# A change to a kernel

A Trainium2 kernel in raw Bass. Each change is traced through the code before it is run; then its result is given, and at the end why.

## The inputs

From the reference program:

~~~python
D_MODEL = 1024
BATCH = 1
SEQ = 128
DEPTH = 2
DEC_BATCH = 1
DEC_SEQ = 512
PAST_LEN = 128
GRID_W = 64
N_BRANCH = 4
BR_W = 256
MLA_H = 4
MLA_NOPE = 64
MLA_ROPE = 32
MLA_V = 64
MLA_Q_LORA = 256
MLA_KV_LORA = 128
GDN_H = 4
GDN_DK = 64
GDN_DV = 64
GDN_CHUNK = 64
SHORT_K = 3
HY_W = 256
HY_BANDS = 16
HY_EMB = 1 + 2 * HY_BANDS
HY_FH = 64
HY_SLOW_DECAY = math.log(1e-2) / 1.5
HY_FAST_DECAY = math.log(1e-2) / 0.3
DA_H = 4
DA_DK = 32
DA_DV = 64
D_FF = 4 * D_MODEL
ROPE_BASE = 10000.0
Q_BLOCK = 128
EPS = 1e-6
IN_SPLITS = (MLA_Q_LORA, MLA_KV_LORA, MLA_ROPE,
             GDN_H * GDN_DK, GDN_H * GDN_DK, GDN_H * GDN_DV, GDN_H * GDN_DV, 2 * GDN_H, 2 * GDN_H,
             3 * HY_W,
             DA_H * 2 * DA_DK, DA_H * 2 * DA_DK, DA_H * DA_DV,
             N_BRANCH * D_MODEL)
kernel_name = 'hybrid_diffusion_prefix_trunk'
~~~

The reference program's inputs, by name, type and shape:

~~~text
x_prompt: float32 [1, 128, 1024]
x_sample: float32 [1, 512, 1024]
cache_mla_ckv: float32 [1, 2, 128, 128]
cache_mla_kpe: float32 [1, 2, 128, 32]
cache_diff_k: float32 [1, 2, 128, 4, 2, 32]
cache_diff_v: float32 [1, 2, 128, 4, 64]
state_gdn: float32 [1, 2, 2, 4, 64, 64]
c: float32 [1, 1024]
c_ctx: float32 [1024]
w_ada: float32 [2, 1024, 6144]
b_ada: float32 [2, 6144]
norm_mix_w: float32 [2, 1024]
norm_mlp_w: float32 [2, 1024]
w_in: float32 [2, 1024, 7088]
mla_q_norm_w: float32 [2, 256]
mla_w_uq: float32 [2, 256, 384]
mla_kv_norm_w: float32 [2, 128]
mla_w_ukv: float32 [2, 128, 512]
gdn_conv_w: float32 [2, 3, 768]
gdn_a_log: float32 [2, 2, 4]
gdn_dt_bias: float32 [2, 2, 4]
gdn_norm_w: float32 [2, 64]
hy_conv_w: float32 [2, 3, 768]
hy_conv_b: float32 [2, 768]
hy_f_w1: float32 [2, 33, 64]
hy_f_b1: float32 [2, 64]
hy_f_w2: float32 [2, 64, 64]
hy_f_b2: float32 [2, 64]
hy_f_w3: float32 [2, 64, 512]
hy_f_freq: float32 [2, 64]
hy_d: float32 [2, 256]
da_lq1: float32 [2, 32]
da_lk1: float32 [2, 32]
da_lq2: float32 [2, 32]
da_lk2: float32 [2, 32]
da_norm_w: float32 [2, 64]
w_branch: float32 [2, 4, 256, 1024]
w_out: float32 [2, 1024, 1024]
mlp_w1: float32 [2, 1024, 4096]
mlp_w2: float32 [2, 4096, 1024]
final_norm_w: float32 [1024]
~~~

## The kernel

This version passes the check below. Parts that the changes do not touch are left out, as marked.

~~~python
import math
from contextlib import ExitStack
import numpy as np
import concourse.bass as bass
from concourse import mybir
F32 = mybir.dt.float32
F32R = mybir.dt.float32r
ALU = mybir.AluOpType
ACT = mybir.ActivationFunctionType
AX = mybir.AxisListType
P = 128
D = 1024
KC = D // P
DEPTH = 2
LAT, CTX = 512, 128
T = LAT + CTX
NT = T // P
SEGS = ((0, LAT), (LAT, T))
HALF = T // 2
# ... lines 20 to 24 left out
RING = 4
N_EARLY, N_LATE = 16, 32
N_ADA = N_EARLY + N_LATE
N_WIN, N_GATE, N_OUT = 24, 32, 8
GROUPS = 4
N_GROUP = 2 * KC + N_EARLY // GROUPS
# ... lines 31 to 36 left out
B_MLP = B_OUT + N_OUT
N_BLOCKS = B_MLP + GROUPS * N_GROUP
PER_SLOT = N_BLOCKS // RING
def mlp_at(q):
    return B_MLP + q + (q + 2) // 4
# ... lines 42 to 44 left out
W_GATE, W_OUT, W_MLP = N_WIN, N_WIN + N_GATE, N_WIN + N_GATE + N_OUT
CV = LAT + CTX + 2
PAD = CV + 2
# ... lines 48 to 67 left out
QUART = LAT // 2
DFT, DFT_W = layout([("ce", 2 * 2 * QUART), ("co", 2 * 2 * QUART), ("ci", 2 * 2 * QUART), ("csp", 2 * CTX), ("win", NT * 512), ("z", T)])
# ... lines 70 to 76 stand in the diff
        self.sem, self.per_layer, self.base, self.unit = sem, per_layer, base, unit
    def nth(self, l, n):
        return self.sem, (l * self.per_layer + (self.base + n)) * self.unit
class Chain:
    def __init__(self, eng, sem, per_layer):
        self.eng, self.sem, self.per_layer, self.n, self.l = eng, sem, per_layer, 0, 0
    def link(self, ins):
        ins.then_inc(self.sem, 1)
        self.n += 1
        self.eng.wait_ge(self.sem, self.l * self.per_layer + self.n)
def trunk(nc, ins, outs, links):
    ctx = ExitStack()
    with ctx:
        def sb(name, shape):
            return ctx.enter_context(nc.sbuf_tensor(name, shape, F32))
        def signal(name, per_layer, base=0, unit=1):
            return Signal(ctx.enter_context(nc.semaphore(name)), per_layer, base, unit)
        def sbr(name, shape):
            return ctx.enter_context(nc.sbuf_tensor(name, shape, F32R))
        h_high = sbr("h_high", [P, KC, T])
        stage = sb("stage", [P, 2, PAD])
        mod = sb("mod", [P, 48, 2])
        mod_a = sb("mod_a", [P, 2, KC, 2])
        rows_kept = sb("rows_kept", [P, 2, P])
        ab_raw = rows_kept.rearrange("p c n -> p (c n)")[:, 0:NT * 16]
        gt_half = sb("gt_half", [P, KC, 2])
        cond = sb("cond_s", [P, KC, 2])
# ... lines 104 to 109 stand in the diff
        w_proj = sbr("w_proj_high", [P, 2, P])
        x_kept = nc.dram_tensor("x_kept", [P, KC, T], F32, kind="Internal").ap()
        ARENA = 22016
        with ExitStack() as mixer:
            h = mixer.enter_context(nc.sbuf_tensor("h_norm", [P, KC, T], F32))
            arena = mixer.enter_context(nc.sbuf_tensor("arena", [P, ARENA], F32))
            ring = mixer.enter_context(nc.sbuf_tensor("w_ring", [P, RING, 10, P], F32))
            par = mixer.enter_context(nc.sbuf_tensor("par", [P, PAR_W], F32))
            con = mixer.enter_context(nc.sbuf_tensor("con", [P, CON_W], F32))
            bout = mixer.enter_context(nc.sbuf_tensor("bout", [P, 4, 2, T], F32))
        FLOW = ARENA - 3 * KC * T - 4 * KC * P
        h_low = sbr("h_low", [P, KC, T])
        z_high = sbr("z_high", [P, KC, T])
        z_low = sbr("z_low", [P, KC, T])
        flow = sb("flow", [P, FLOW])
        w_high = sbr("w_high", [P, 2, KC, P])
        w_low = sbr("w_low", [P, 2, KC, P])
        x = sb("x_res", [P, KC, T])
        W_END = ARENA - KC * T
        ring_low = sbr("w_ring_low", [P, RING, 10, P])
# ... lines 130 to 135 stand in the diff
            a, w = PAR[name]
            return par[rows, a:a + w]
        def c_(name, rows=slice(0, P)):
            a, w = CON[name]
            return con[rows, a:a + w]
# ... lines 141 to 157 left out
        dft = cv(DFT_W)
# ... lines 159 to 172 left out
        def table(name):
            a, w = DFT[name]
            return dft[:, a:a + w]
        ce, co, ci = (table(n).rearrange("p (k c f) -> p k c f", k=2, c=2) for n in ("ce", "co", "ci"))
# ... lines 177 to 182 stand in the diff
        hspec = dft[:, at_win:at_win + 2048].rearrange("p (f s c n) -> p f s c n", f=2, s=2, c=2)
# ... lines 184 to 251 left out
        hid_sq = tg
# ... lines 253 to 257 left out
        ring_in = [signal(f"ring_in{j}", PER_SLOT, N_EARLY // RING, 16) for j in range(RING)]
# ... lines 259 to 264 stand in the diff
        mod_ready = signal("mod_ready", 2)
        residual = signal("residual_added", 40, 1)
        x_squared = signal("x_squared", 16)
# ... lines 268 to 276 stand in the diff
        filt_arg = signal("filt_arg", 2)
# ... lines 278 to 380 left out
        gate_act = signal("gate_act", N_GATE)
# ... lines 382 to 393 stand in the diff
        hid_ready = signal("hid_ready", 32)
# ... lines 395 to 398 left out
# ... lines 399 to 404 stand in the diff
            return psA[:, 0:2, :] if f == 0 else psD[:, 1].rearrange("p (b n) -> p b n", b=2)
# ... lines 406 to 434 left out
        def late_at(b, i):
            return psD[:, b, 960 + 2 * i:962 + 2 * i]
        def dense_banks(b):
# ... lines 438 to 443 stand in the diff
        block = ctx.enter_context(nc.Block())
        @block.sync
        def _(sp):
            sp.dma_start(cond[:], ins["cond"]).then_inc(cond_in.sem, 16)
            sp.dma_start(con[:, 0:CON_FIRST], ins["const"][:, 0:CON_FIRST]).then_inc(const_in.sem, 16)
# ... lines 449 to 479 left out
        def _(pool):
# ... lines 481 to 487 left out
            def low_part(l, n, slot, more=0):
                pool.wait_ge(w_high_in.sem, l * N_SPLIT + more + (n + 1))
                g.tensor_tensor(w_low[:, n % 2], ring[:, slot, 0:KC, :], w_high[:, n % 2].bitcast(F32),
                                ALU.subtract).then_inc(w_low_in.sem, 1)
            def projection_low(l, i):
                pool.wait_ge(*proj_high_in.nth(l, i + 1))
                at = 2 * i % RING
# ... lines 495 to 506 stand in the diff
# ... lines 507 to 646 left out
        def _(pe):
            mm = nc.tensor.matmul
            def split_part(out, par_, k, w_, x_, first=False, final=False):
                for s in range(2):
                    last = mm(out[:, s, 0:HALF], w_[:, par_, k, :], x_[:, k, s * HALF:(s + 1) * HALF], start=first,
                              stop=final)
                return last
# ... lines 654 to 670 left out
            def landed(l, place, turns=0):
                j = place % RING
                pe.wait_ge(ring_in[j].sem, (l * PER_SLOT + turns + ((N_EARLY + place) // RING + 1)) * 16)
# ... lines 674 to 682 left out
            def first_norm_sum():
                for c in range(KC):
                    pe.wait_ge(*x_squared.nth(0, c + 1))
                    for a, b in SEGS:
# ... lines 687 to 730 stand in the diff
                pe.nop().then_inc(block_done.sem, 1)
            def gate_input_rows(l):
                for part, src in enumerate((h_high, h_low)):
# ... lines 734 to 744 left out
            def hyena(l):
                flat = psA[0:64, 2:4, :].rearrange("p b n -> p (b n)")
                def windowed(tiles):
                    for t in tiles:
                        if t in (2, 3):
# ... lines 750 to 756 stand in the diff
                for a, b in SEGS:
# ... lines 758 to 1353 left out
            def mlp_group(l, g, start=False):
                def early(j):
                    landed(l, early_at(j), g * (N_GROUP // RING))
                    rows_of(psA[:, 1, 0:P], early_at(j) % RING, j, PACK).then_inc(block_done.sem, 1)
                def turn_early(j):
                    if j == PACK - 1:
                        turn_rows(l, psA[:, 0, bass.ds(g * (2 * PACK), 2 * PACK)], N_LATE, PACK, g)
# ... lines 1361 to 1369 stand in the diff
                    else:
                        pe.wait_ge(hid_relu.sem, l * 32 + g * 8 + (j - 1))
                    dense_split(dense_banks(j % 2), j % 2, h_high, h_low, (w_low_in.sem, weights_at(j)))
                    if j % 4 == 1:
                        early(j // 4)
                    if j % 4 == 2:
                        turn_early(j // 4)
                for m in range(KC):
                    pe.wait_ge(w_high_in.sem, weights_at(KC + m))
                    if m < 2:
                        pe.wait_ge(hid_relu.sem, l * 32 + g * 8 + (7 + m))
                    else:
                        pe.wait_ge(residual.sem, l * 40 + g * 8 + (1 + 8 + m - 1))
                    dense_split(dense_banks(m % 2), m % 2, z_high, z_low, (w_low_in.sem, weights_at(KC + m)),
                                (lambda k: (hid_ready.sem, l * 32 + g * 8 + (k + 1))) if m == 0 else None)
                    if m % 4 == 1:
                        early(2 + m // 4)
                    if m % 4 == 2:
                        turn_early(2 + m // 4)
# ... lines 1389 to 1403 left out
            for l in range(DEPTH):
# ... lines 1405 to 1410 left out
                mla(l)
# ... lines 1412 to 1422 stand in the diff
            chain = Chain(act, act_chain.sem, links[1])
            def evac(l, n, dst):
                act.wait_ge(*block_done.nth(l, n + 1))
                a(halves(dst), dense_banks(n % 2)[:, :, 0:HALF], ACT.Copy).then_inc(dense_out.sem, 1)
            def evac_apart(l, n, lat, ctx_):
                act.wait_ge(*block_done.nth(l, n + 1))
                src = dense_banks(n % 2)
                a(lat[:, 0:HALF], src[:, 0, 0:HALF], ACT.Copy)
                a(lat[:, HALF:LAT], src[:, 1, 0:LAT - HALF], ACT.Copy)
                a(ctx_, src[:, 1, LAT - HALF:HALF], ACT.Copy).then_inc(dense_out.sem, 1)
            def win_high(l, n):
                high_part(l, n, n)
# ... lines 1435 to 1442 stand in the diff
                act.wait_ge(ring_in[j].sem, (l * PER_SLOT + turns + ((N_EARLY + place) // RING + 1)) * 16)
                act.wait_ge(block_done.sem, l * N_BLOCKS + turns * RING + (RING + N_EARLY + place - back + 1))
                a(w_high[:, n % 2], ring[:, j, 0:KC, :], ACT.Copy).then_inc(w_high_in.sem, 1)
# ... lines 1446 to 1481 stand in the diff
# ... lines 1482 to 1512 left out
                def square(c):
                    act.wait_ge(*g_silu.nth(l, c + 1))
                    a(rn[:, c], qkv[:, c], ACT.Square).then_inc(qk_sq.sem, 1)
# ... lines 1516 to 1745 left out
            def mlp_high(l, q, g):
                high_part(l, mlp_at(q), W_MLP + q, g * (N_GROUP // RING), 2 if q < 2 else mlp_at(q) - mlp_at(q - 2))
            def mlp_group(l, g, made, at_end=False):
                for q in range(made, 1):
                    mlp_high(l, q, g)
# ... lines 1751 to 1772 stand in the diff
            act.wait_ge(cond_in.sem, 16)
            a(cond_t[:], cond[:], ACT.Tanh, scale=0.5).then_inc(cond_tanh.sem, 1)
# ... lines 1775 to 1786 stand in the diff
# ... lines 1787 to 1789 left out
# ... lines 1790 to 1803 stand in the diff
            v = nc.vector
            chain = Chain(dve, dve_chain.sem, links[0])
            link = chain.link
            def norm_scale(which, name):
                return v.scalar_tensor_tensor(out=mod_a[:, which], in0=mod[:, which * 24 + 8:which * 24 + 16],
# ... lines 1809 to 1836 stand in the diff
                i = n % 6
                if bias is None:
                    link(v.tensor_scalar(dst, st[:, 1:1 + CV], w[:, 3 * i + 1:3 * i + 2], None, ALU.mult))
# ... lines 1840 to 1857 left out
            def hyena(l):
                w, bias = p_("hcw"), p_("hcb")
                r = slice(0, 64)
                flat = psA[0:64, 2:4, :].rearrange("p b n -> p (b n)")[:, 0:T]
                def windowed(tiles):
                    for t in tiles:
# ... lines 1864 to 1866 left out
# ... lines 1867 to 1873 stand in the diff
                        sin_arg(l, 2, flat, p_("hb2", r), r)
# ... lines 1875 to 1880 stand in the diff
# ... lines 1881 to 2309 left out
            def mla(l):
# ... lines 2311 to 2331 left out
                for n in range(4):
                    dve.wait_ge(*d_rot_ps.nth(l, n + 1))
                    dst = (d_q if n < 2 else d_k)[:, n % 2, 0:LAT]
# ... lines 2335 to 2337 left out
                for n in range(5):
                    dve.wait_ge(*rot_ps.nth(l, n + 1))
                    dst = m_q[64:96, n - 1, 0:LAT] if n else kpe[64:96, 0:LAT]
# ... lines 2341 to 2353 left out
            def merge(l):
                for i in range(N_FLOW, N_GATE):
# ... lines 2356 to 2360 left out
                    v.scalar_tensor_tensor(out=halves(mt), in0=halves(tg[:, b]), scalar=1.0, in1=ps, op0=ALU.add, op1=ALU.mult)\
                        .then_inc(proj_used.sem, 1)
                    dve.wait_ge(*proj_used.nth(l, i + 1))
# ... lines 2364 to 2371 stand in the diff
                TAIL = (N_GATE - N_FLOW) // 2
# ... lines 2373 to 2380 left out
                norm_scale(1, "nmlp").then_inc(mod_ready.sem, 1)
                dve.wait_ge(*mod_ready.nth(l, 2))
            def sum_squares(l, c, at_end):
                n = at_end * (KC - 2) + c
# ... lines 2385 to 2391 stand in the diff
                        sum_squares(l, m - 1, 0)
# ... lines 2393 to 2398 stand in the diff
                mlp_group(l, GROUPS - 1, True)
            def mlp_group(l, g, at_end):
                def keep_early(j):
                    dve.wait_ge(block_done.sem,
                                l * N_BLOCKS + g * N_GROUP + (RING + N_EARLY + early_at(j) + 1))
                    keep_rows(psA[:, 1, 0:P], N_LATE)
                for j in range(KC):
                    dve.wait_ge(hid_square.sem, l * 32 + g * 8 + (j + 1))
                    v.tensor_copy(z_high[:, j], hid_sq[:, j % 2]).then_inc(hid_high.sem, 1)
                    dve.wait_ge(hid_high.sem, l * 32 + g * 8 + (j + 1))
                    v.tensor_tensor(z_low[:, j], hid_sq[:, j % 2], z_high[:, j].bitcast(F32), ALU.subtract)\
                        .then_inc(hid_ready.sem, 1)
# ... lines 2411 to 2421 stand in the diff
            v.scalar_tensor_tensor(out=cond_t[:], in0=cond_t[:], scalar=1.0, in1=cond[:], op0=ALU.add, op1=ALU.mult)\
                .then_inc(first_rows_in.sem, 1)
            dve.wait_ge(first_rows_in.sem, 1)
            v.tensor_scalar(cond_pad[:, :, 2 * PACK - 2:2 * PACK], cond_t[:], 0.5, None, ALU.mult).then_inc(residual.sem, 1)
            for i in range(N_EARLY // RING):
                dve.wait_ge(block_done.sem, RING + (i + 1) * RING)
                v.tensor_copy(first_rows[:, i * P:(i + 1) * P], psA[:, i, 0:P]).then_inc(first_rows_in.sem, 1)
# ... lines 2429 to 2439 stand in the diff
                dve.wait_ge(*turned_ps.nth(l, 0))
                link(v.tensor_tensor(mod[:, 0:16], psA[:, 0, 0:32].rearrange("p (m s) -> p m s", s=2),
# ... lines 2442 to 2448 stand in the diff
                mla(l)
# ... lines 2450 to 2459 stand in the diff
        "w_mlp": (DEPTH, GROUPS * 2 * KC, P, KC * P), "par": (DEPTH, P, PAR_W), "dft": (P, DFT_W)}
# ... lines 2461 to 2464 left out
    def put(dst, table, name, value, rows=slice(0, P)):
# ... lines 2466 to 2497 left out
    dft = np.zeros((P, DFT_W), np.float32)
    f = np.arange(QUART)
    halves = {}
    for name, n in (("ce", np.arange(0, LAT, 2)), ("co", np.arange(1, LAT, 2))):
        a = 2 * np.pi * ((n[:, None] * f[None]) % (2 * LAT)) / (2 * LAT)
        halves[name] = np.stack([np.cos(a), np.sin(a)], 1)
# ... lines 2504 to 2529 left out
    con, dft = constants()
# ... lines 2531 to 2596 left out
def build(nc):
    ins = {k: nc.dram_tensor(f"in_{k}", s, F32, kind="ExternalInput").ap() for k, s in SPEC.items()}
    outs = {k: nc.dram_tensor(f"out_{k}", s, F32, kind="ExternalOutput").ap() for k, s in OUTS.items()}
# ... lines 2600 to 2609 left out
    st = r["out_state"].reshape(DEPTH, 2, 64, 2, 2, 64).transpose(0, 3, 4, 1, 2, 5)
# ... lines 2611 to 2614 left out
~~~

## The check

Each version is built for the chip and then run in the instruction-level simulator with its race detector on. The run must end, and the outputs must be finite and agree with the reference within bounds. A version can fail by a data race, a semaphore race, a deadlock, NaN or inf, wrong values, a read of memory that it has not written, or a refusal by the build. The simulator fills memory that was never written with NaN and refuses most reads of bytes that still belong to an earlier tile.

## Change 1, to the kernel above

~~~diff
--- before.py
+++ after.py
@@ -70,7 +70,7 @@
 TWO_PI_HI = 6.28125
 TWO_PI_LO = 2 * math.pi - TWO_PI_HI
 ROUND = 12582912.0
-DVE_LINKS = 227
+DVE_LINKS = 235
 ACT_LINKS = 7
 class Signal:
     def __init__(self, sem, per_layer, base=0, unit=1):
@@ -104,6 +104,7 @@
         cond_pad = sb("cond_pad", [P, KC, 32 + 2 * (PACK - 1)])
         cond_t = sb("cond_t", [P, KC, 2])
         rs = sb("rs", [P, T])
+        shift_s = sb("shift_of_two_blocks", [P, 2, 2])
         lam_s = sb("lam_s", [P, 72])
         att_s = sb("att_s", [P, 240])
         q_pad_odd = sb("q_pad_odd", [P, 4, P])
@@ -130,6 +131,7 @@
         par_high = sbr("par_reused", [P, PAR_W])
         con_high = sbr("con_reused", [P, CON_W])
         bout_low = sbr("bout_low", [P, 4, 2, T])
+        sqs = bout.rearrange("p b c t -> p (b c) t")
         psD = ctx.enter_context(nc.psum_tensor("ps_dense", [P, 2, 1024], F32))
         psA = ctx.enter_context(nc.psum_tensor("ps_aux", [P, 4, 512], F32))
         def p_(name, rows=slice(0, P)):
@@ -177,6 +179,8 @@
         dcsp = table("csp").rearrange("p (c f) -> p c f", c=2)
         win = table("win").rearrange("p (t c) -> p t c", t=NT)
         zf = table("z")[0:33]
+        at_z = DFT["z"][0]
+        assert at_z + DFT["z"][1] == DFT_W
         at_win = DFT["win"][0]
         v_odd = flat_filt[:, 0:1024].rearrange("p (f c n) -> p f c n", f=2, c=2)
         vspec = flat_filt[:, 1024:2048].rearrange("p (s c n) -> p s c n", s=2, c=2)
@@ -259,6 +263,7 @@
         block_done = signal("block_done", N_BLOCKS, RING + N_EARLY)
         params_in = signal("params_and_tables_in", 2, 0, 16)
         dft_in = signal("dft_in", 1, 0, 16)
+        z_in = signal("filter_positions_in", 1, 0, 16)
         first_rows_in = signal("condition_and_first_rows_in", 0)
         rows_in = signal("modulation_rows_in", N_TURN)
         turned_ps = signal("modulation_turned_ps", N_TURN, N_EARLY // PACK)
@@ -268,9 +273,9 @@
         squares_in = signal("squares_summed", 2 * (KC - 2))
         sumsq_done = signal("sumsq_done", 2)
         rstd_ready = signal("rstd_ready", 2)
-        x_scaled = signal("x_scaled", 16)
-        h_ready = signal("h_ready", 16)
-        h_last = signal("context_columns_shifted", 16)
+        x_scaled = signal("x_and_unscaled_blocks_scaled", KC + 2)
+        h_shifted = signal("first_h_shifted", 0)
+        y_used = signal("unscaled_steps_done", 2 * KC)
         dense_out = signal("dense_out", N_WIN)
         conv_out = signal("conv_out", 12)
         filt_ps = signal("filt_ps", 2 + NT)
@@ -382,12 +387,11 @@
         proj_used = signal("proj_used", N_GATE)
         x_out = signal("x_kept_out", 1, 0, 16)
         x_back = signal("x_back", KC, 0, 16)
-        merged_high = signal("merged_high", KC)
         merged_ready = signal("merged_ready", KC)
         w_high_in = signal("w_high_ready", N_SPLIT)
         w_low_in = signal("w_low_ready", N_SPLIT)
-        h_high_in = signal("h_high_ready", 2 * KC)
-        h_split = signal("h_split", 2 * KC)
+        h_high_in = signal("unscaled_and_h_high_ready", 2 * KC)
+        h_low_in = signal("unscaled_and_h_low_ready", 2 * KC)
         hid_relu = signal("hid_relu", 32)
         hid_square = signal("hid_square", 32)
         hid_high = signal("hid_high", 32)
@@ -399,6 +403,20 @@
         dve_chain = signal("dve_chain", 0)
         act_chain = signal("act_chain", 0)
         held_waits = signal("held_waits", 0)
+        def norm_of(l, which):
+            return 2 * l + which
+        def y_high_of(l, which, c):
+            return h_high_in.nth(norm_of(l, which), c + 1)
+        def y_low_of(l, which, c):
+            return h_low_in.nth(norm_of(l, which), c + 1)
+        def h_high_of(l, which, c):
+            return h_high_in.nth(norm_of(l, which), KC + c + 1)
+        def h_low_of(l, which, c):
+            return h_low_in.nth(norm_of(l, which), KC + c + 1)
+        def y_step(l, which, n):
+            return y_used.nth(norm_of(l, which) - 1, n)
+        def block_scaled(l, which, b):
+            return x_scaled.nth(norm_of(l, which), KC + b + 1)
         def halves(ap):
             return ap.rearrange("p (s n) -> p s n", s=2)
         def spectrum(f):
@@ -438,6 +456,12 @@
             return psD[:, b, :].rearrange("p (s n) -> p s n", s=2)
         def aux_banks(b):
             return psA[:, 2 * b:2 * b + 2, :]
+        def sum_bank(l, which):
+            if l == 0 and which == 0:
+                return psD[:, 0, :]
+            b = 0 if which else 2
+            return psA[:, b:b + 2, :].rearrange("p b n -> p (b n)")
+        shift_bank = psA[:, 1, 400:404]
         def held(eng, *event):
             eng.wait_ge(*event)
             eng.nop().then_inc(held_waits.sem, 1)
@@ -495,12 +519,17 @@
                 g.tensor_tensor(ring_low[:, at, KC:KC + 2, :], ring[:, at, KC:KC + 2, :], w_proj[:].bitcast(F32), ALU.subtract)\
                     .then_inc(proj_low_in.sem, 1)
             for l in range(DEPTH):
+                if l:
+                    for n in range(2):
+                        low_part(l, n, n)
                 held(pool, *residual.nth(l, 0))
                 held(pool, *block_done.nth(l, 0))
-                pool.dma_start(dft, ins["dft"]).then_inc(dft_in.sem, 16)
-                for n in range(2):
-                    low_part(l, n, n)
-                held(pool, *x_scaled.nth(l, KC))
+                pool.dma_start(zf, ins["dft"][0:33, at_z:DFT_W]).then_inc(z_in.sem, 16)
+                pool.dma_start(dft[:, 0:at_z], ins["dft"][:, 0:at_z]).then_inc(dft_in.sem, 16)
+                if l == 0:
+                    for n in range(2):
+                        low_part(l, n, n)
+                held(pool, *x_scaled.nth(norm_of(l, 0), KC))
                 pool.dma_start(x_kept, x[:]).then_inc(x_out.sem, 16)
                 for n in range(2, 8):
                     low_part(l, n, n % RING)
@@ -687,44 +716,104 @@
                         last = mm(psD[:, 0, a:b], c_("ones"), h[:, c, a:b], start=c == 0, stop=c == KC - 1)
                 last.then_inc(sumsq_done.sem, 1)
             def norm_sum(l, at_end):
+                out = sum_bank(l + at_end, 1 - at_end)
                 pe.wait_ge(*squares_in.nth(l, (1 + at_end) * (KC - 2)))
                 for a, b in SEGS:
-                    mm(psD[:, 0, a:b], c_("ones"), h[:, KC - 2, a:b], start=True, stop=False)
+                    mm(out[:, a:b], c_("ones"), sqs[:, KC - 2, a:b], start=True, stop=False)
                 pe.wait_ge(*x_squared.nth(l, (2 + at_end) * KC))
                 for a, b in SEGS:
-                    last = mm(psD[:, 0, a:b], c_("ones"), h[:, KC - 1, a:b], start=False, stop=True)
+                    last = mm(out[:, a:b], c_("ones"), sqs[:, KC - 1, a:b], start=False, stop=True)
                 last.then_inc(sumsq_done.sem, 1)
             def filter_first(l):
                 pe.wait_ge(const_rest_in.sem, 32)
                 pe.wait_ge(*params_in.nth(l, 1))
-                pe.wait_ge(*dft_in.nth(l, 1))
+                pe.wait_ge(*z_in.nth(l, 1))
                 out = psA[0:64, 2:4, :].rearrange("p b n -> p (b n)")
                 for a, b in SEGS:
                     last = mm(out[:, a:b], p_("w1", slice(0, 33)), zf[:, a:b], start=True, stop=True)
                 last.then_inc(filt_ps.sem, 1)
-            def first_blocks(l, which):
-                n = W_MLP if which else 0
+            def first_blocks():
                 for kk in range(0, KC, 2):
                     for b in range(2):
                         if kk == 0:
-                            if which:
-                                pe.wait_ge(*residual.nth(l, 7 + b))
-                            pe.wait_ge(*w_low_in.nth(l, n + b + 1))
+                            pe.wait_ge(*w_low_in.nth(0, b + 1))
                         for k in (kk, kk + 1):
                             if b == 0:
-                                pe.wait_ge(*h_high_in.nth(l, which * KC + k + 1))
+                                pe.wait_ge(*h_high_of(0, 0, k))
                             split_part(dense_banks(b), b, k, w_high, h_high, k == 0)
                             split_part(dense_banks(b), b, k, w_low, h_high)
                 for b in range(2):
                     for k in range(KC):
                         if b == 0:
-                            pe.wait_ge(*h_split.nth(l, which * KC + k + 1))
-                        if which == 0 and b == 0 and k == 0:
-                            filter_first(l)
+                            pe.wait_ge(*h_low_of(0, 0, k))
+                        if b == 0 and k == 0:
+                            filter_first(0)
                         last = split_part(dense_banks(b), b, k, w_high, h_low, False, k == KC - 1)
                     last.then_inc(block_done.sem, 1)
+            def unscaled_blocks(l, which):
+                n = W_MLP if which else 0
+                pe.wait_ge(*mod_ready.nth(l, 1 + which))
+                if which:
+                    pe.wait_ge(*residual.nth(l, KC - 1))
+                for b in range(2):
+                    place = mlp_at(b) if which else b
+                    landed(l, place)
+                    for k in range(KC):
+                        last = mm(shift_bank[:, 2 * b:2 * b + 2], ring[:, place % RING, k, :],
+                                  mod[:, which * 24 + k, 0:2], start=k == 0, stop=k == KC - 1)
+                last.then_inc(y_used.sem, 1)
+                def rest_of_second(k):
+                    if k == 0:
+                        pe.wait_ge(*w_low_in.nth(l, n + 2))
+                    split_part(dense_banks(1), 1, k, w_low, h_high).then_inc(y_used.sem, 1)
+                for k in range(KC):
+                    if k == 2:
+                        if which:
+                            pe.wait_ge(*y_low_of(l, which, KC - 2))
+                        norm_sum(l if which else l - 1, 1 - which)
+                    pe.wait_ge(*y_high_of(l, which, k))
+                    for b in range(2):
+                        if k == 0:
+                            pe.wait_ge(*w_high_in.nth(l, n + b + 1))
+                            if not which:
+                                pe.wait_ge(*residual.nth(l - 1, 39 + b))
+                        split_part(dense_banks(b), b, k, w_high, h_high, k == 0)
+                        if b == 0:
+                            if k == 0:
+                                pe.wait_ge(*w_low_in.nth(l, n + 1))
+                            split_part(dense_banks(b), b, k, w_low, h_high)
+                    if k:
+                        rest_of_second(k - 1)
+                rest_of_second(KC - 1)
+                for b in range(2):
+                    for k in range(KC):
+                        if b == 0:
+                            pe.wait_ge(*y_low_of(l, which, k))
+                        last = split_part(dense_banks(b), b, k, w_high, h_low, False, k == KC - 1)
+                        if b == 1 and k < KC - 1:
+                            last.then_inc(y_used.sem, 1)
+                    last.then_inc(block_done.sem, 1)
+                    if b == 0 and not which:
+                        pe.wait_ge(*rstd_ready.nth(l, 1))
+                        filter_first(l)
+            def next_block(l, which, low_ready):
+                out = dense_banks(0)
+                pe.wait_ge(*block_scaled(l, which, 0))
+                for k in range(KC):
+                    pe.wait_ge(*h_high_of(l, which, k))
+                    split_part(out, 0, k, w_high, h_high, k == 0)
+                pe.wait_ge(*low_ready)
+                for k in range(KC):
+                    split_part(out, 0, k, w_low, h_high)
+                for k in range(KC):
+                    pe.wait_ge(*h_low_of(l, which, k))
+                    last = split_part(out, 0, k, w_high, h_low, False, k == KC - 1)
+                last.then_inc(block_done.sem, 1)
             def win_block(l, n):
                 pe.wait_ge(*w_high_in.nth(l, n + 1))
+                if n == 2 and l:
+                    next_block(l, 0, w_low_in.nth(l, n + 1))
+                    return
                 pe.wait_ge(*dense_out.nth(l, n - 1))
                 dense_split(dense_banks(n % 2), n % 2, h_high, h_low, w_low_in.nth(l, n + 1))
             for _ in range(RING):
@@ -750,7 +839,10 @@
                             pe.wait_ge(*filt_out.nth(l, t - 1))
                         mm(psA[:, t % 2 if t < 4 else 2, :], ssin[0:64, t * P:(t + 1) * P], p_("w3", slice(0, 64)), start=True,
                            stop=True).then_inc(filt_ps.sem, 1)
-                first_blocks(l, 0)
+                if l:
+                    unscaled_blocks(l, 0)
+                else:
+                    first_blocks()
                 held(pe, *mod_ready.nth(l, 1))
                 win_block(l, 2)
                 held(pe, *filt_sin.nth(l, 1))
@@ -1361,9 +1453,13 @@
                 def weights_at(j):
                     return l * N_SPLIT + g * (2 * KC) + (W_MLP + j + 1)
                 if start:
-                    first_blocks(l, 1)
+                    unscaled_blocks(l, 1)
+                    pe.wait_ge(*rstd_ready.nth(l, 2))
                     early(0)
-                for j in range(2 if start else 0, KC):
+                    pe.wait_ge(w_high_in.sem, weights_at(2))
+                    next_block(l, 1, (w_low_in.sem, weights_at(2)))
+                    turn_early(0)
+                for j in range(3 if start else 0, KC):
                     pe.wait_ge(w_high_in.sem, weights_at(j))
                     if j < 2:
                         pe.wait_ge(residual.sem, l * 40 + g * 8 + (1 + 7 + j))
@@ -1412,11 +1508,9 @@
                 attention(l)
                 merge(l)
                 out_proj(l)
-                pe.wait_ge(*mod_ready.nth(l, 2))
-                norm_sum(l, 0)
                 mlp(l)
-                pe.wait_ge(*residual.nth(l, 39))
-                norm_sum(l, 1)
+            pe.wait_ge(*residual.nth(DEPTH - 1, 39))
+            norm_sum(DEPTH - 1, 1)
         @block.scalar
         def _(act):
             a = nc.scalar.activation
@@ -1435,8 +1529,14 @@
             def evac_conv(l, n):
                 if n >= 2:
                     act.wait_ge(*conv_out.nth(l, n - 1))
-                evac_apart(l, n, stage[:, n % 2, 1:1 + LAT], stage[:, n % 2, 3 + LAT:3 + T])
-                if n + 2 < 14:
+                lat, ctx_ = stage[:, n % 2, 1:1 + LAT], stage[:, n % 2, 3 + LAT:3 + T]
+                if l and n < 2:
+                    act.wait_ge(*block_scaled(l, 0, n))
+                    a(lat, lat, ACT.Identity, bias=shift_s[:, n, 0:1])
+                    a(ctx_, ctx_, ACT.Identity, bias=shift_s[:, n, 1:2]).then_inc(dense_out.sem, 1)
+                else:
+                    evac_apart(l, n, lat, ctx_)
+                if n + 2 < 14 and not (l and n == 0):
                     win_high(l, n + 2)
             def high_part(l, place, n, turns=0, back=2):
                 j = place % RING
@@ -1446,36 +1546,48 @@
             def projection_high(l, i):
                 act.wait_ge(*block_done.nth(l, B_GATE + 2 * i))
                 a(w_proj[:], ring[:, 2 * i % RING, KC:KC + 2, :], ACT.Copy).then_inc(proj_high_in.sem, 1)
-            def square(l, c, n):
+            def square(l, c, n, dst=sqs):
                 act.wait_ge(*residual.nth(l, n))
-                a(h[:, c], x[:, c], ACT.Square).then_inc(x_squared.sem, 1)
+                a(dst[:, c], x[:, c], ACT.Square).then_inc(x_squared.sem, 1)
             def squares(l):
+                act.wait_ge(*mod_ready.nth(l, 2))
                 for c in range(KC):
                     if c + 2 < N_OUT:
                         high_part(l, B_OUT + c + 2, W_OUT + c + 2)
+                    if c == KC - 2:
+                        mlp_high(l, 0, 0)
                     if c == KC - 1:
-                        mlp_high(l, 0, 0)
                         nc.scalar.preload_act_table(ACT.Ln)
+                        mlp_high(l, 1, 0)
                     square(l, c, c + 1)
+                    unscaled_high(1, c)
+            def unscaled_high(which, c):
+                for s, (p, q) in enumerate(SEGS):
+                    last = a(h_high[:, c, p:q], x[:, c, p:q], ACT.Identity, scale=mod_a[:, which, c, s:s + 1])
+                last.then_inc(h_high_in.sem, 1)
             def root(l, which):
                 act.wait_ge(*sumsq_done.nth(l, which + 1))
-                chain.link(a(rs[:], psD[:, 0, 0:T], ACT.Ln, scale=1.0 / D, bias=c_("eps")))
+                chain.link(a(rs[:], sum_bank(l, which)[:, 0:T], ACT.Ln, scale=1.0 / D, bias=c_("eps")))
                 a(rs[:], rs[:], ACT.Exp, scale=-0.5).then_inc(rstd_ready.sem, 1)
-                if which:
-                    mlp_high(l, 1, 0)
-            def modulate(l, which):
-                act.wait_ge(*mod_ready.nth(l, 1 + which))
+            def modulate():
                 for c in range(KC):
-                    act.wait_ge(*x_scaled.nth(l, which * KC + c + 1))
-                    a(h[:, c, 0:LAT], h[:, c, 0:LAT], ACT.Identity, scale=mod_a[:, which, c, 0:1],
-                      bias=mod[:, which * 24 + c, 0:1]).then_inc(h_ready.sem, 1)
-                    high_of_h(l, which * KC + c, c)
-                    if which == 0 and c == 0:
-                        win_high(l, 1)
-            def high_of_h(l, n, c):
-                act.wait_ge(*h_ready.nth(l, n + 1))
-                act.wait_ge(*h_last.nth(l, n + 1))
-                a(h_high[:, c], h[:, c], ACT.Copy).then_inc(h_high_in.sem, 1)
+                    act.wait_ge(*h_shifted.nth(0, c + 1))
+                    a(h_high[:, c], h[:, c], ACT.Copy).then_inc(h_high_in.sem, 1 if c else KC + 1)
+                    if c == 0:
+                        win_high(0, 1)
+            def shifted(l, which):
+                for c in range(KC):
+                    act.wait_ge(*x_scaled.nth(norm_of(l, which), c + 1))
+                    act.wait_ge(*y_step(l, which, 1 + c + 1))
+                    for s, (p, q) in enumerate(SEGS):
+                        last = a(h_high[:, c, p:q], sqs[:, c, p:q], ACT.Identity,
+                                 bias=mod[:, which * 24 + c, s:s + 1])
+                    last.then_inc(h_high_in.sem, 1)
+                    if c == 5:
+                        if which:
+                            mlp_high(l, 2, 0)
+                        else:
+                            win_high(l, 2)
             def hyena(l):
                 def sine(n):
                     act.wait_ge(*filt_arg.nth(l, n))
@@ -1751,22 +1863,39 @@
                 for j in range(KC):
                     if j + 1 >= made:
                         mlp_high(l, j + 1, g)
-                    act.wait_ge(block_done.sem, l * N_BLOCKS + g * N_GROUP + (RING + N_EARLY + mlp_at(j) + 1))
-                    if j >= 2:
-                        act.wait_ge(hid_ready.sem, l * 32 + g * 8 + (j - 1))
-                    a(halves(hid_sq[:, j % 2]), dense_banks(j % 2)[:, :, 0:HALF], ACT.Relu).then_inc(hid_relu.sem, 1)
+                    if made and j < 2:
+                        act.wait_ge(*block_scaled(l, 1, j))
+                        for s, (p, q) in enumerate(SEGS):
+                            last = a(hid_sq[:, j, p:q], hid_sq[:, j, p:q], ACT.Relu, bias=shift_s[:, j, s:s + 1])
+                        last.then_inc(hid_relu.sem, 1)
+                    else:
+                        act.wait_ge(block_done.sem, l * N_BLOCKS + g * N_GROUP + (RING + N_EARLY + mlp_at(j) + 1))
+                        if j >= 2:
+                            act.wait_ge(hid_ready.sem, l * 32 + g * 8 + (j - 1))
+                        a(halves(hid_sq[:, j % 2]), dense_banks(j % 2)[:, :, 0:HALF], ACT.Relu).then_inc(hid_relu.sem, 1)
                     act.wait_ge(hid_relu.sem, l * 32 + g * 8 + (j + 1))
                     a(hid_sq[:, j % 2], hid_sq[:, j % 2], ACT.Square).then_inc(hid_square.sem, 1)
                 for m in range(1, KC):
                     mlp_high(l, KC + m, g)
                     if at_end and m >= 2:
                         square(l, m - 2, 8 + g * 8 + m - 1)
-                if at_end:
+                if at_end and l + 1 < DEPTH:
+                    win_high(l + 1, 0)
+                    square(l, KC - 2, 8 + g * 8 + KC - 1)
+                    nc.scalar.preload_act_table(ACT.Ln)
+                    act.wait_ge(*mod_ready.nth(l + 1, 1))
+                    for c in range(5):
+                        unscaled_high(0, c)
+                    win_high(l + 1, 1)
+                    square(l, KC - 1, 8 + g * 8 + KC)
+                    for c in range(5, KC):
+                        unscaled_high(0, c)
+                elif at_end:
                     nc.scalar.preload_act_table(ACT.Ln)
                     for m in (KC - 2, KC - 1):
                         square(l, m, 8 + g * 8 + m + 1)
             def mlp(l):
-                mlp_group(l, 0, 2)
+                mlp_group(l, 0, 3)
                 with act.Fori(0, GROUPS - 2) as g:
                     mlp_group(l, g + 1, 0)
                 mlp_group(l, GROUPS - 1, 0, True)
@@ -1775,12 +1904,15 @@
             act.wait_ge(x_in.sem, 16)
             act.wait_ge(const_in.sem, 16)
             for c in range(KC):
-                square(0, c, 0)
+                square(0, c, 0, h)
             for l in range(DEPTH):
                 chain.l, chain.n = l, 0
                 root(l, 0)
-                win_high(l, 0)
-                modulate(l, 0)
+                if l:
+                    shifted(l, 0)
+                else:
+                    win_high(l, 0)
+                    modulate()
                 act.wait_ge(const_rest_in.sem, 32)
                 hyena(l)
                 gdn(l)
@@ -1790,14 +1922,14 @@
                 high_part(l, B_OUT + 1, W_OUT + 1, 0, 3)
                 squares(l)
                 root(l, 1)
-                modulate(l, 1)
+                shifted(l, 1)
                 mlp(l)
                 n_links = chain.n
             assert n_links == links[1], ("ACT_LINKS", n_links)
             chain.l, chain.n = DEPTH, 0
             root(DEPTH, 0)
             for c in range(KC):
-                act.wait_ge(*x_scaled.nth(DEPTH, c + 1))
+                act.wait_ge(*x_scaled.nth(norm_of(DEPTH, 0), c + 1))
                 a(h[:, c], h[:, c], ACT.Identity, scale=c_("fin")[:, c:c + 1]).then_inc(y_ready.sem, 1)
         @block.vector
         def _(dve):
@@ -1809,28 +1941,70 @@
                                               scalar=1.0, in1=p_(name).unsqueeze(2).to_broadcast([P, KC, 2]),
                                               op0=ALU.add, op1=ALU.mult)
             def norm(l, which):
-                ahead = l == 0 and which == 0
-                if not ahead:
+                if l == DEPTH:
                     dve.wait_ge(*rstd_ready.nth(l, which + 1))
                 if l == DEPTH:
                     scale_all()
                     return
-                for c in range(KC + 1):
-                    if c < KC and not ahead:
-                        v.tensor_tensor(h[:, c], x[:, c], rs[:], ALU.mult).then_inc(x_scaled.sem, 1)
-                    if c:
-                        dve.wait_ge(*x_scaled.nth(l, which * KC + c))
-                        v.tensor_scalar(h[:, c - 1, LAT:T], h[:, c - 1, LAT:T], mod_a[:, which, c - 1, 1:2],
-                                        mod[:, which * 24 + c - 1, 1:2], ALU.mult, ALU.add).then_inc(h_last.sem, 1)
+                def first_shift(c):
+                    dve.wait_ge(*x_scaled.nth(0, c + 1))
+                    for s, (p, q) in enumerate(SEGS):
+                        last = v.tensor_scalar(h[:, c, p:q], h[:, c, p:q], mod_a[:, 0, c, s:s + 1], mod[:, c, s:s + 1],
+                                               ALU.mult, ALU.add)
+                    last.then_inc(h_shifted.sem, 1)
+                first_shift(0)
                 for c in range(KC):
-                    low_of_h(l, which * KC + c, c)
-            def scale_all():
+                    if c + 1 < KC:
+                        first_shift(c + 1)
+                    dve.wait_ge(*h_high_of(0, 0, c))
+                    v.tensor_tensor(h_low[:, c], h[:, c], h_high[:, c].bitcast(F32), ALU.subtract)                        .then_inc(h_low_in.sem, 1 if c else KC + 1)
+            def unscaled_low(l, which, c):
+                dve.wait_ge(*y_high_of(l, which, c))
+                for s, (p, q) in enumerate(SEGS):
+                    last = v.scalar_tensor_tensor(out=h_low[:, c, p:q], in0=x[:, c, p:q], scalar=mod_a[:, which, c, s:s + 1],
+                                                  in1=h_high[:, c, p:q].bitcast(F32), op0=ALU.mult, op1=ALU.subtract)
+                last.then_inc(h_low_in.sem, 1)
+            def keep_shift(l, which):
+                dve.wait_ge(*y_step(l, which, 1))
+                v.tensor_copy(shift_s.rearrange("p b s -> p (b s)"), shift_bank)
+            def scaled_norm(l, which):
+                def shifted_low(c):
+                    dve.wait_ge(*h_high_of(l, which, c))
+                    if c < KC - 1:
+                        dve.wait_ge(*y_step(l, which, 1 + KC + c + 1))
+                    else:
+                        dve.wait_ge(*block_done.nth(l, (mlp_at(1) if which else 1) + 1))
+                    for s, (p, q) in enumerate(SEGS):
+                        last = v.scalar_tensor_tensor(out=h_low[:, c, p:q], in0=sqs[:, c, p:q],
+                                                      scalar=mod[:, which * 24 + c, s:s + 1],
+                                                      in1=h_high[:, c, p:q].bitcast(F32), op0=ALU.add, op1=ALU.subtract)
+                    last.then_inc(h_low_in.sem, 1)
+                def scale_block(b):
+                    dve.wait_ge(*block_done.nth(l, (mlp_at(b) if which else b) + 1))
+                    src = dense_banks(b)
+                    if which:
+                        last = v.tensor_tensor(halves(hid_sq[:, b]), src[:, :, 0:HALF], halves(rs[:]), ALU.mult)
+                    else:
+                        st = stage[:, b]
+                        v.tensor_tensor(st[:, 1:1 + HALF], src[:, 0, 0:HALF], rs[:, 0:HALF], ALU.mult)
+                        v.tensor_tensor(st[:, 1 + HALF:1 + LAT], src[:, 1, 0:LAT - HALF], rs[:, HALF:LAT], ALU.mult)
+                        last = v.tensor_tensor(st[:, 3 + LAT:3 + T], src[:, 1, LAT - HALF:HALF], rs[:, LAT:T], ALU.mult)
+                    last.then_inc(x_scaled.sem, 1)
+                dve.wait_ge(*rstd_ready.nth(l, which + 1))
                 for c in range(KC):
-                    v.tensor_tensor(h[:, c], x[:, c], rs[:], ALU.mult).then_inc(x_scaled.sem, 1)
-            def low_of_h(l, n, c):
-                dve.wait_ge(*h_high_in.nth(l, n + 1))
-                v.tensor_tensor(h_low[:, c], h[:, c], h_high[:, c].bitcast(F32), ALU.subtract)\
-                    .then_inc(h_split.sem, 1)
+                    for s, (p, q) in enumerate(SEGS):
+                        last = v.scalar_tensor_tensor(out=sqs[:, c, p:q], in0=x[:, c, p:q], scalar=mod_a[:, which, c, s:s + 1],
+                                                      in1=rs[:, p:q], op0=ALU.mult, op1=ALU.mult)
+                    last.then_inc(x_scaled.sem, 1)
+                scale_block(0)
+                shifted_low(0)
+                shifted_low(1)
+                scale_block(1)
+                for c in range(2, KC):
+                    shifted_low(c)
+            def scale_all(more=0):
+                for c in range(KC):
+                    v.tensor_tensor(h[:, c], x[:, c], rs[:], ALU.mult).then_inc(x_scaled.sem, 1 if c + 1 < KC else 1 + more)
             def conv(l, n, dst, w, bias):
                 dve.wait_ge(*dense_out.nth(l, n + 1))
                 st = stage[:, n % 2]
@@ -1867,7 +2041,6 @@
                         f, b = hprod[:, at:at + 256], hprod[:, at + 256:at + 512]
                         v.tensor_tensor(filt[:, t, 0], f, b, ALU.add)
                         v.tensor_tensor(filt[:, t, 1], b, f, ALU.subtract).then_inc(filt_out.sem, 1)
-                dve.wait_ge(*dft_in.nth(l, 1))
                 sin_arg(l, 1, flat, p_("hb1", r), r)
                 for n, dst in enumerate((hx0[:, 0], hx0[:, 1], hx1[:, 0], hx1[:, 1], hv[:, 0], hv[:, 1])):
                     if n == 2:
@@ -1875,6 +2048,7 @@
                     conv(l, n, dst, w, bias)
                     if n == 3:
                         dve.wait_ge(*x_out.nth(l, 1))
+                        dve.wait_ge(*dft_in.nth(l, 1))
                     if n in (3, 4):
                         windowed(((0, 1), (2, 3, 4))[n - 3])
                 dve.wait_ge(*ab_rows_ps.nth(l, 1))
@@ -2364,8 +2538,7 @@
                     link(v.tensor_tensor(x[:, d], x[:, d], mt, ALU.add))
                     if i < N_GATE - KC:
                         continue
-                    v.tensor_copy(z_high[:, d], x[:, d]).then_inc(merged_high.sem, 1)
-                    dve.wait_ge(*merged_high.nth(l, d + 1))
+                    link(v.tensor_copy(z_high[:, d], x[:, d]))
                     v.tensor_tensor(z_low[:, d], x[:, d], z_high[:, d].bitcast(F32), ALU.subtract)\
                         .then_inc(merged_ready.sem, 1)
                 dve.wait_ge(*turned_ps.nth(l, N_LATE))
@@ -2385,7 +2558,7 @@
                 dve.wait_ge(*x_squared.nth(l, (1 + at_end) * KC + c + 1))
                 if c > 1:
                     dve.wait_ge(*squares_in.nth(l, n - 1))
-                v.tensor_tensor(h[:, c], h[:, c], h[:, c - 1], ALU.add).then_inc(squares_in.sem, 1)
+                v.tensor_tensor(sqs[:, c], sqs[:, c], sqs[:, c - 1], ALU.add).then_inc(squares_in.sem, 1)
             def out_proj(l):
                 for m in range(KC):
                     if m >= 2:
@@ -2393,6 +2566,11 @@
                     dve.wait_ge(*block_done.nth(l, B_OUT + m + 1))
                     dve.wait_ge(*x_back.nth(l, m + 1))
                     add_residual(x[:, m], aux_banks(m % 2), gt_half[:, m]).then_inc(residual.sem, 1)
+                    if m == KC - 1:
+                        keep_shift(l, 1)
+                    if m:
+                        unscaled_low(l, 1, m - 1)
+                unscaled_low(l, 1, KC - 1)
             def mlp(l):
                 with dve.Fori(0, GROUPS - 1) as g:
                     mlp_group(l, g, False)
@@ -2411,11 +2589,20 @@
                 for m in range(KC):
                     if at_end and m >= 2:
                         sum_squares(l, m - 1, 1)
+                    if at_end and m == KC - 1 and l + 1 < DEPTH:
+                        for c in range(2):
+                            unscaled_low(l + 1, 0, c)
                     dve.wait_ge(block_done.sem, l * N_BLOCKS + g * N_GROUP + (RING + N_EARLY + mlp_at(KC + m) + 1))
                     dve.wait_ge(residual.sem, l * 40 + g * 8 + (1 + m + 1))
                     add_residual(x[:, m], dense_banks(m % 2), mod[:, 40 + m]).then_inc(residual.sem, 1)
                     if m == 5:
                         keep_early(PACK - 1)
+                    if at_end and m == KC - 2 and l + 1 < DEPTH:
+                        begin(l + 1)
+                if at_end and l + 1 < DEPTH:
+                    keep_shift(l + 1, 0)
+                    for c in range(2, KC):
+                        unscaled_low(l + 1, 0, c)
             v.memset(cond_pad[:], 0.0)
             v.memset(stage[:], 0.0)
             dve.wait_ge(cond_tanh.sem, 1)
@@ -2429,11 +2616,11 @@
                 if i == 2:
                     dve.wait_ge(x_in.sem, 16)
                     dve.wait_ge(*rstd_ready.nth(0, 1))
-                    scale_all()
+                    scale_all(2)
             dve.wait_ge(x_in.sem, 16)
-            for l in range(DEPTH):
+            def begin(l):
+                assert l == 0 or chain.n == links[0], ("DVE_LINKS", chain.n)
                 chain.l, chain.n = l, 0
-                dve.wait_ge(*residual.nth(l, 0))
                 dve.wait_ge(*params_in.nth(l, 1))
                 v.memset(stage[:, :, 0:1], 0.0)
                 link(v.memset(stage[:, :, 1 + LAT:3 + LAT], 0.0))
@@ -2442,7 +2629,13 @@
                                      p_("bada")[:, 0:16].unsqueeze(2).to_broadcast([P, 16, 2]), ALU.add))
                 norm_scale(0, "nmix").then_inc(mod_ready.sem, 1)
                 dve.wait_ge(*mod_ready.nth(l, 1))
-                norm(l, 0)
+            for l in range(DEPTH):
+                if l == 0:
+                    dve.wait_ge(*residual.nth(0, 0))
+                    begin(0)
+                    norm(0, 0)
+                else:
+                    scaled_norm(l, 0)
                 dve.wait_ge(const_rest_in.sem, 32)
                 hyena(l)
                 gdn(l)
@@ -2450,10 +2643,9 @@
                 attention(l)
                 merge(l)
                 out_proj(l)
-                norm(l, 1)
+                scaled_norm(l, 1)
                 mlp(l)
-                n_links = chain.n
-            assert n_links == links[0], ("DVE_LINKS", n_links)
+            assert chain.n == links[0], ("DVE_LINKS", chain.n)
             norm(DEPTH, 0)
 SPEC = {"const": (P, CON_W), "x": (P, KC, T), "cond": (P, KC, 2), "w_early": (DEPTH, N_EARLY, P, KC * P), "w_late": (DEPTH, N_LATE, P, KC * P),
         "w_in": (DEPTH, N_WIN, P, KC * P), "w_gate": (DEPTH, N_GATE, P, 10 * P), "w_out": (DEPTH, N_OUT, P, KC * P),
~~~

### Trace

1. Hunks in order.
   - DVE_LINKS goes 227→235. New SBUF `shift_s` [P,2,2]; `sqs` is a view of `bout`.
   - `z_in` is split from `dft_in`. `x_scaled` is now KC+2 per norm; `h_shifted` and `y_used` are new; `h_high_in`/`h_low_in` count 16 per norm.
   - `sum_bank` is psD 0 at the very first norm, psA 0-1 for which=1, psA 2-3 for which=0. `shift_bank` is psA bank 1, columns 400:404.
   - Pool: `low_part` moves ahead for l=1, and the table DMA is split.
   - PE: `unscaled_blocks`, `next_block`, moved `norm_sum`.
   - ACT: `unscaled_high`, `shifted`, in-place bias for the first two blocks, `made`=3.
   - DVE: `unscaled_low`, `keep_shift`, `scaled_norm`, `begin(l+1)` inside the last MLP group, later `dft_in` wait.

2. Link count. `link(v.tensor_copy(z_high...))` runs for the last KC=8 gates, and 227+8=235. `begin(1)` asserts the count before resetting it. Its own links belong to layer 1, and the printed instructions after it in the MLP link nothing. `add_residual` is not printed, but it also runs inside `dve.Fori`, where a Python-side count could not work.

3. `y_used`: 16 per norm. One for the shift, 8 from `rest_of_second`, 7 from the last pass with `k < KC - 1`: 16. `y_step(l,which,1+c+1)` means the last read of unscaled `h_high[c]` is done: block 1's `w_low` is the fourth use. `1+KC+c+1` covers `h_low[c]` for c<7, and `block_done` covers c=7.

4. `h_high_in`: norm 0 adds 9 then 7×1 = 16, and `h_high_of(0,0,c)` waits 9+c. Norms 1, 2 and 3 add 8 unscaled and 8 shifted. `h_low_in` is identical. `x_scaled`: norm 0 gives 7+3=10, norms 1-3 give 8+2, so the final wait 40+c+1 meets `scale_all`.

5. Aliases. After the mixer scope closes, `h_low` lies on `h`, `z_high`/`z_low` on arena 0:10240, `x` on arena 16896:22016, `bout_low` on `bout`. Does `sqs` overwrite live branch outputs? `square(l, c, c + 1)` waits a residual of `out_proj`, which follows every projection matmul on PE. Later `scaled_norm` overwrites `sqs` after `rstd_ready`, hence after `norm_sum` read it. DVE's last `shifted_low` waits ACT's last `h_high`, so mixer writes from DVE cannot overtake ACT's reads.

6. PSUM at which=1. PE waits `residual.nth(l, KC - 1)`, seven additions, so m=6 has left psA 0-1. The shift writes bank 1. Could `norm_sum` write bank 1 during `keep_shift`'s read? PE waits `y_low_of(l, which, KC - 2)`, and DVE issues `unscaled_low(...,6)` after `keep_shift`; the Trainium skill's PSUM page calls the VectorE queue strict FIFO. Its rule that two engines in one bank and quadrant collide is therefore respected. ACT's Ln read ends before `rstd_ready.nth(l,2)`, which PE awaits before `early(0)`.

7. Do the shift groups destroy each other? Block 0's eight matmuls finish before block 1's `start=True`; the same page says that flag clears bits, not data. The two groups use separate columns, so both results survive. `norm_sum` writes only 0:128 of bank 1.

8. PSUM at which=0. Sums go to psA 2-3, unused by the MLP; `filter_first` follows `rstd_ready.nth(l, 1)`. Bank 1 was last read by `keep_early` at m=5, before `begin`'s `mod_ready`, which PE awaits. psD bank pairs are reused after `residual.nth(l - 1, 39 + b)`: m=6 for pair 0, m=7 for pair 1.

9. Cycle hunt at the layer boundary. DVE at m=6 adds the residual, then `begin(1)` waits `turned_ps.nth(1,0)`. PE's final `turn_early(3)` follows its m=6 block and needs rows kept at m=5: available. DVE at m=7 waits `y_high_of` 0 and 1. ACT has residual 39 and `mod_ready`; its `win_high(1,0)` needs block 18, which is m=6. `win_high(1,1)` needs block 19, PE's m=7 block, whose weights are already made. Square 7 then needs residual 40, which DVE gives after its two lows. PE's sum at k=2 needs that square and `squares_in` 12. No printed cycle. The guards of the parameter and ring DMAs are left out; whether a parameter load waits the last residual cannot be read.

10. Cycle hunt at which=1. ACT's `mod_ready.nth(l,2)` wait now precedes `high_part` for block OUT+2. DVE signals it before `out_proj` starts, so nothing in later output blocks is required. `mlp_high(l,0,0)` at c=6 waits OUT6, whose weights were made at c=4. PE runs `unscaled_blocks` k=0,1, then the sum. ACT has issued every unscaled high before `root`. DVE's `scale_block(0)` waits block 0, which needs only unscaled lows, already issued. This closes.

11. Weight slots. `w_high_in` order is win 0, 1 at the MLP's end, 2 in `shifted` at c=5, 3 in `evac_conv` n=1; n=0 is skipped when l. In the MLP 0 and 1 are made in `squares`, 2 in `shifted`, 3 at j=2 with `made`=3. `mlp_high(l,2,0)` uses back=3, so it waits block `mlp_at(0)`. Block order B, B+1, early B+2, B+3 matches PE's new order.

12. First two blocks. HALF=320: `stage` takes 1:321, 321:513 and 515:643, with `rs` pieces of 320, 192 and 128. ACT adds `shift_s` in place after `block_scaled`. For MLP, Relu with bias precedes Square, separated by the `hid_relu` wait. PE overwrites bank pair 0 after `block_scaled(...,0)`; pair 1 waits `dense_out` 2 or `hid_relu` 2, both after `scale_block(1)`. Algebraically rstd·(Wᵀ(a·x)) + Wᵀ·shift equals the old value.

13. Same-engine read-after-write on DVE: the Vector page says the drain is no fence. `unscaled_low` reads `x` behind `y_high_of`, which ACT gives after the residual. `shifted_low` reads `sqs` behind `h_high_of`, after `x_scaled`. `begin` waits `mod_ready` before `mod_a` is a scalar. All are covered.

14. Tables. `zf` is 33 rows at `at_z`; the rest goes up to `at_z`, and the z columns are last by assert. PE waits `z_in`. The first printed use of `win` is `windowed` at n=3, behind the moved `dft_in` wait. PE's transforms of `hv` follow convolutions 4 and 5 on DVE, after that wait. The pool still waits for all residuals and blocks before writing there.

15. Weighing. The riskiest new access is `begin(1)` ahead of the last residual, with `unscaled_low` between two additions. The printed side closes through PE's `turn_early` before m=7 and ACT's square after residual 39; only the unseen parameter load remains open. The psA bank 1 sharing closes on `y_low_of(l, which, KC - 2)`. With no fault found in the printed lines, the forecast is a pass.

Verdict before the run: it passes the check (chance of passing: 77 in 100).

### Result

The version passed the check. It also gave the right result on a Trainium2 chip.

## Why change 1 passed

A near version failed with a data race:

~~~text
PsumBankConflict: PSUM bank conflict (core 0): PE WRITE(ps_aux) and the earlier Activation READ(ps_aux) both use PSUM bank 5, partitions 0-31, and nothing orders them: the earlier instruction is Activation instruction #442 and engine PE is only synchronized with Activation instructions through #441.
Prior Instruction I-24521 : ACT Activation wait:S[sumsq_done]>=2 out=[dt.float32@rs_set:[[640, 128], [1, 640]]] in=[dt.float32@ps_aux_set:[[2048, 128], [1, 640]], dt.float32@con_set:[[3496, 128], [1, 1]], 0.0009765625, 0] func=ActivationFunctionType.Ln  update:S[act_chain]++1
[cut]
~~~

From that version to this one:

~~~diff
--- before.py
+++ after.py
@@ -1455,4 +1455,5 @@
                 if start:
                     unscaled_blocks(l, 1)
+                    pe.wait_ge(*rstd_ready.nth(l, 2))
                     early(0)
                     pe.wait_ge(w_high_in.sem, weights_at(2))
~~~

`sum_bank(l, 1)` puts the second norm's sums in `psA[:, 0:2]`. The Ln in `root` reads its first 640 columns, which is all of `psA[:, 0]` and columns 0:128 of `psA[:, 1]`. `early(0)` then writes `psA[:, 1, 0:P]`, the same bank. PE's ACT waits inside `unscaled_blocks` cover only weight highs, unscaled highs and the squares (`x_squared`, in `norm_sum`), all issued before `root`, so none of them orders the Ln. The block `scaled` wait sits in `next_block`, after `early(0)`.

The added `pe.wait_ge(*rstd_ready.nth(l, 2))` closes this: the Exp that increments it follows the Ln through `chain.link`. Without it, the near run stopped on bank 5, `ps_aux`, with ACT #442 (the Ln waiting `S[sumsq_done]>=2`, 640 columns) unordered and PE synchronized only through #441. The message does not name the PE instruction; `early(0)` is likely. In the kernel before the change the sums lay in `psD[:, 0]`, so `early(0)` did not share their bank.

The deciding rule, two engines in one bank and quadrant must be ordered, is in the Trainium skill's PSUM page and in the message.

The trace in hindsight. The forecast was right. Step 6 decided it: it names the Ln's read of `psA` 0-1 and the `rstd_ready.nth(l,2)` wait before `early(0)`. Step 15 then ranked `begin(1)` as riskiest and closed bank 1 with `y_low_of` alone, which orders `keep_shift`, not the Ln. One step is false: step 10, "needs only unscaled lows"; block 0 also waits on `w_high_in`, `w_low_in`, `y_high_of` and the sum. Its conclusion stands. The recounted numbers hold: 16 for `y_used`, 10 for `x_scaled`, 235 links, squares 12, block 18 as m=6. Step 9's parameter and ring guards lie in left-out lines; the clean run settles them for the simulator. Step 2's remark on `add_residual` was a guess.

To carry over. When a reduction's sums move into a PSUM bank that another matmul group uses, find the next PE write to that bank and check that it waits on the reader's completion, not on earlier work of the same reader engine.
